# A change to a kernel

A Trainium2 kernel in raw Bass. Each change is traced through the code before it is run; then its result is given, and at the end why.

## The inputs

From the reference program:

~~~python
D_MODEL = 1024
BATCH = 1
SEQ = 256
DEPTH = 2
DN_HEADS = 8
DN_HEAD_DIM = 128
DN_WIDTH = DN_HEADS * DN_HEAD_DIM
DN_CONV = 4
DN_CHUNK = 64
SWA_Q_HEADS = 16
SWA_KV_HEADS = 2
SWA_HEAD_DIM = 64
SWA_GROUP = SWA_Q_HEADS // SWA_KV_HEADS
SWA_WIDTH = SWA_Q_HEADS * SWA_HEAD_DIM
SWA_KV_WIDTH = SWA_KV_HEADS * SWA_HEAD_DIM
WINDOW = 128
SWA_BLOCK = 128
ROPE_THETA = 500000.0
ROPE_DIM = SWA_HEAD_DIM // 4
D_FF = 2816
FFN_CONV = 3
EPS = 1e-6
IN_SIZES = (3 * DN_WIDTH, DN_WIDTH, DN_HEADS, DN_HEADS, SWA_WIDTH, SWA_KV_WIDTH, SWA_KV_WIDTH, D_MODEL, D_MODEL)
IN_TOTAL = 4 * DN_WIDTH + 2 * DN_HEADS + SWA_WIDTH + 2 * SWA_KV_WIDTH + 2 * D_MODEL
ATT_HEADS = 8
ATT_HEAD_DIM = 64
ATT_WIDTH = ATT_HEADS * ATT_HEAD_DIM
IDX_HEADS = 4
IDX_DIM = 64
TOPK_MAX = 256
Q_BLOCK = 128
M_HEADS = 4
M_HEAD_DIM = 128
M_WIDTH = M_HEADS * M_HEAD_DIM
CHUNK = 128
CONV_K = 4
ROPE_THETA_2 = 10000.0
_drawn_inputs = setup_inputs
def setup_inputs(seed=0):
    out = dict(first_inputs(seed))
    for name, value in second_inputs(seed + 1).items():
        if name != "x":
            out[name + "_2"] = value
    return out
def setup_inputs(seed=0):
    import zlib
    import numpy as np
    out = dict(_drawn_inputs(seed))
    spreads = {}
    factors = {'norm_mix': 2.865,
     'dn_norm': 3.683,
     'swa_q_norm': 8.0,
     'swa_k_norm': 8.0,
     'ffn_conv_b': 3.102,
     'ffn1_norm_2': 4.249,
     'mix_norm_2': 2.928,
     'conv_b_2': 25.696,
     'q_norm_2': 8.0,
     'k_norm_2': 8.0,
     'm_norm_2': 6.422,
     'ffn2_norm_2': 6.161}
    for name, (base, spread) in spreads.items():
        noise = np.random.default_rng([zlib.crc32(name.encode()), seed]).standard_normal(out[name].shape)
        drawn = base * np.exp(spread * noise) if base else spread * noise
        out[name] = jnp.asarray(drawn.astype(out[name].dtype))
    for name, factor in factors.items():
        out[name] = (out[name] * factor).astype(out[name].dtype)
    return out
~~~

## The kernel

This version passes the check below. Parts that the changes do not touch are left out, as marked.

~~~python
from contextlib import ExitStack
import numpy as np
import concourse.bass as bass
from concourse import mybir
F32 = mybir.dt.float32
I32 = mybir.dt.int32
F32R = mybir.dt.float32r
ALU = mybir.AluOpType
ACT = mybir.ActivationFunctionType
AXX = mybir.AxisListType.X
P = 128
T = 256
D = 1024
KT = D // P
LAYERS = 2
DFF = 2816
FT = DFF // P
FP = FT // 2
# ... lines 19 to 22 left out
NS = 3
# ... lines 24 to 35 left out
C_ALL = C_COL + 8
# ... lines 37 to 43 left out
    for at, half in ((C_PERM1, 8), (C_PERM2, 32)):
# ... lines 45 to 71 left out
VA = dict(b_ada=0, norm_mix=48, norm_ffn=56, dn_norm=64, swa_q_norm=65, swa_k_norm=66)
VB = dict(dn_conv=0)
VC = dict(ffn_conv=0, ffn_conv_b=66)
# ... lines 75 to 80 stand in the diff
        for i in range(FP + 1):
# ... lines 82 to 97 stand in the diff
        out.append(("s2", l, 0))
        for kind, n in (("aq", 2), ("qi", 1), ("qk", 4), ("vm", 2), ("om", 2), ("out", 4)):
            out.extend((kind, l, i) for i in range(n))
# ... lines 101 to 109 stand in the diff
        if key[0] == "ada":
            n_ada += 1
            M_OF.append(("modulated", n_ada))
        else:
            M[key] = n_m
            n_m += 1
            if key[0] in WHOLE:
                M_OF.append(("multiplied", n_m))
            else:
# ... lines 119 to 125 stand in the diff
        bank = [ctx.enter_context(nc.psum_tensor(f"bank{i}", [P, 512], F32)) for i in range(8)]
        L, B = bank[0:2], bank[2:8]
        LV = [b[:, :].rearrange("p (m t) -> p m t", m=2) for b in L]
        K = sb("constants", P, C_ALL)
# ... lines 130 to 132 left out
        vcol = sb("vcol", P, 8, P)
        heads = sb("heads", P, R_ALL)
        nea = sb("nea", P, 16)
        ccol = sb("ccol", P, KT)
        modc = sb("modc", P, 48)
        scol = sb("scol", P, 16)
# ... lines 139 to 148 left out
        gab = sb("gab", P, KT, T)
        gbb = sb("gbb", P, KT, T)
        swq = sb("swq", P, KT, T)
# ... lines 152 to 157 stand in the diff
            if len(shape) == 2:
                return v.rearrange("p (a b) -> p a b", a=shape[0])
            if len(shape) == 3:
                return v.rearrange("p (a b c) -> p a b c", a=shape[0], b=shape[1])
            return v
        qkv = ar(0, 24, T)
        QM, LL, LO = ar(6144, 4, 4, P), ar(8192, 4, 4, P), ar(10240, 4, 4, P)
        Y, YT, W = ar(12288, 4, 4, P), ar(14336, 4, 4, P), ar(16384, 4, 4, P)
# ... lines 166 to 168 left out
        CV, RV = ar(10240, 2, 512), ar(11264, 2, 512)
# ... lines 170 to 172 left out
        h_low = rounded("h_low", 12288, KT, T)
        WH = [rounded(f"weights_high{i}", 14336 + 4096 * i, KT, T) for i in range(2)]
# ... lines 175 to 181 stand in the diff
        PT = ar(3072, 2, 384)
        atT = ar(12288, KT, T)
        FA, FB = ar(4096, 2, 512), ar(5120, 2, 512)
# ... lines 185 to 191 left out
        IX, IW, IM = zf[:, 0:384], zf[:, 384:768], zf[:, 768:1152]
        IT = zf[:, 1152:1920].rearrange("p (a b) -> p a b", a=2)
        rowst = ar(0, 8, P)
        xin = ar(1024, 2, D)
        crow, hrow = ar(3072, P), ar(3200, P)
# ... lines 197 to 202 left out
        def k(at, n=P):
# ... lines 204 to 206 left out
        ident, ones = k(C_IDENT), k(C_ONES)
        def vc(tile, l, row):
            return vcol[:, VT[tile, l], row:row + 1]
        VT = {(t_, l): (3 * l + t_ if t_ < 3 else 6 + l) for t_ in range(4) for l in range(LAYERS)}
        def bcast(v, n):
            return v.unsqueeze(2).to_broadcast([P, v.shape[1], n])
        def over(v, n):
            return v.unsqueeze(1).to_broadcast([P, n, v.shape[1]])
        def sem(name):
            return ctx.enter_context(nc.semaphore(name))
        inputs_landed = sem("inputs_landed")
        output_stored = sem("output_stored")
        chunk_multiplied = sem("chunk_multiplied")
        start_transposed = sem("start_transposed")
        norm_sum = sem("norm_sum")
        mod_summed = sem("mod_summed")
# ... lines 223 to 242 left out
        m_nums = sem("m_nums")
        m_turned = sem("m_turned")
# ... lines 245 to 250 stand in the diff
        conv_done = sem("conv_done")
        chunk_modulated = sem("chunk_modulated")
        chunk_split = sem("chunk_split")
# ... lines 254 to 272 left out
        x_done = sem("x_done")
# ... lines 274 to 290 left out
        head_factor = sem("head_factor")
# ... lines 292 to 307 left out
        head_normed = sem("head_normed")
# ... lines 309 to 312 left out
        w_landed = [ctx.enter_context(nc.semaphore(f"weights_landed{i}")) for i in range(NS)]
# ... lines 314 to 317 left out
        for n, l, c in xs:
            X0[n, l] = total_x
            x_steps.append([total_x + (u + 1) * c // 4 for u in range(4)])
# ... lines 321 to 326 stand in the diff
                return conv_done, 12 * l + i + 1
            if kind == "qk":
                return conv_done, 24 + 4 * l + i + 1
            if kind in ("swq", "z", "ga", "gb", "aq", "qi", "vm", "om"):
                return in_copied, INC[key]
            if kind in ("dno", "swo"):
                return merged, 8 * l + 4 * (kind == "swo") + i + 1
            if kind == "wo":
                return x_done, X0["wo", l] + 2 * i + 2
            if kind == "out":
                return x_done, X0["out", l] + i + 1
            if kind == "ua":
                return fconv_done, FP * l + i + 1
            fi = {"ul": l, "g1": 2 + 2 * l, "u1": 2 + 2 * l, "g2": 3 + 2 * l, "u2": 3 + 2 * l}[kind]
            if kind[0] == "g":
                return ffn_act, FP * fi + i + 1
            return hidden_ready, FP * fi + i + 1
        INC, n_inc = {}, 0
        for key in chunks:
# ... lines 346 to 348 left out
        by_turn = {r: key for key, r in R.items()}
        block = ctx.enter_context(nc.Block())
        def slot(q):
            return ring[q % NS]
        wname = dict(ua="w_up", ul="w_up", g1="ffn1_w_gate_2", u1="ffn1_w_up_2", g2="ffn2_w_gate_2", u2="ffn2_w_up_2",
                     ud="w_down", d1="ffn1_w_down_2", d2="ffn2_w_down_2", ada="w_ada", dno="w_dn_out", swo="w_swa_out",
                     wo="w_o", out="w_out_2")
        wcol = dict(qkv=0, z=3072, swq=4112, ga=5392, gb=6416, ul=DFF)
# ... lines 357 to 363 stand in the diff
            total[q % NS] += 16 * (len(S1_COLS) if kind == "s1" else len(S2_COLS) if kind == "s2" else 1)
            landed[q] = total[q % NS]
        @block.sync
        def _(sp):
            n_in = [0]
# ... lines 369 to 377 stand in the diff
                    for name, r0 in rows.items():
# ... lines 379 to 392 left out
                        load(rowst[r0:r0 + src.shape[0], VT[tile, l], :], src)
# ... lines 394 to 428 stand in the diff
        @block.tensor
        def _(pe):
            mm, tr = nc.tensor.matmul, nc.tensor.transpose
            cnt = dict(rs=0, rp=0, sc=0, pt=0, pv=0, lot=0)
            def arrive(key):
                q = Q[key]
                pe.wait_ge(w_landed[q % NS], landed[q])
                if key in R and R[key] >= 2:
                    pe.wait_ge(*release(by_turn[R[key] - 2]))
                return slot(q)[:, 0:2 * D].rearrange("p (t n) -> p t n", t=KT)
            def linear3(key, high, low, norm=None):
                n = SI[key]
                wh, wl = WH[n % 2], WL[n % 2]
                pe.wait_ge(chunk_split, n + 1)
# ... lines 443 to 463 left out
            def sum_squares(ni):
                for t in range(KT):
                    if t % 2 == 0:
                        pe.wait_ge(squares_ready, 4 * ni + t // 2 + 1)
                    last = mm(B[4][:, 0:T], ones, tmp[:, t, :], start=(t == 0), stop=(t == KT - 1))
                last.then_inc(norm_sum, 1)
# ... lines 470 to 548 left out
            def ffn(ka, kb, kc, l, ni, fi):
                for i in range(FP + 1):
# ... lines 551 to 556 stand in the diff
                n = SI[kc, l, i]
                pe.wait_ge(chunk_split, n + 1)
                pe.wait_ge(hidden_ready, FP * fi + i + 1)
                wh, wl = (w[n % 2][:, :, :].rearrange("p a b -> p (a b)") for w in (WH, WL))
                for t in range(2):
                    for m in range(KT):
                        o = B[m // 2][:, (m % 2) * T:(m % 2) * T + T]
                        cols = slice(t * D + m * P, t * D + (m + 1) * P)
                        high, low = hidH[:, i % 3, t * T:(t + 1) * T], hidL[:, i % 3, t * T:(t + 1) * T]
                        mm(o, wh[:, cols], high, start=(i == 0 and t == 0 and m % 2 == 0), stop=False, skip_group_check=True)
# ... lines 567 to 577 stand in the diff
            for u, b in enumerate((B[3], B[4], B[5], L[0])):
                for m in range(2):
                    for tt in range(2):
# ... lines 581 to 599 stand in the diff
                        pe.wait_ge(head_squared, n + 1)
# ... lines 601 to 606 stand in the diff
                rope([swq[:, 2 * j:2 * j + 2, :] for j in range(4)] + [kd[:, :, :]], [True] * 5, C_PERM1)
                pe.wait_ge(rope_added, cnt["rp"])
                pe.wait_ge(head_normed, 8 * l + 8)
# ... lines 610 to 698 left out
                for i in range(4):
                    pe.wait_ge(out_squared, 4 * l + i + 1)
                    if i >= 2:
                        pe.wait_ge(out_factor, 4 * l + i - 1)
# ... lines 703 to 708 stand in the diff
                for i in range(4):
# ... lines 710 to 795 left out
        def _(dve):
            v = nc.vector
            count = [0]
            def then(*ins):
                for i in ins:
                    i.then_inc(v_chain, 1)
                count[0] += len(ins)
                dve.wait_ge(v_chain, count[0])
            B5v = B[5][:, :].rearrange("p (c n) -> p c n", c=2)
            made = [0]
            def split(upto):
                while made[0] < min(upto, len(SPLIT)):
                    n = made[0]
                    q = Q[SPLIT[n]]
                    dve.wait_ge(chunk_rounded, n + 1)
                    raw = slot(q)[:, 0:2 * D].rearrange("p (t n) -> p t n", t=KT)
                    v.tensor_tensor(WL[n % 2][:, :, :], raw, WH[n % 2][:, :, :].bitcast(F32), ALU.subtract).then_inc(chunk_split, 1)
                    made[0] += 1
            def modulate(l, i):
# ... lines 815 to 821 stand in the diff
                    if t < KT - 1:
# ... lines 823 to 828 stand in the diff
                for t in range(KT):
                    v.scalar_tensor_tensor(out=(tmp if biased else h)[:, t, :], in0=x[:, t, :], scalar=cols(t), in1=rinv[:, :],
# ... lines 831 to 834 left out
            def conv(key, n, taps, cols, bias):
                dve.wait_ge(chunk_multiplied, M[key] + 1)
# ... lines 837 to 839 left out
                dst = CV[:, n % 2, :].rearrange("p (m t) -> p m t", m=2)
                causal_taps(ps, dst, taps, cols, bias, conv_done)
            def causal_taps(ps, dst, taps, cols, bias, signal):
# ... lines 843 to 845 left out
                for s in range(1, taps):
                    ins = [v.scalar_tensor_tensor(out=dst[:, m, s:T], in0=ps[:, m, 0:T - s], scalar=cols(taps - 1 - s, m),
# ... lines 848 to 917 left out
            def hidden(key, fi, i, act, ahead):
                dve.wait_ge(chunk_multiplied, M[key] + 1)
                if i >= 2:
                    dve.wait_ge(hidden_ready, FP * fi + i - 1)
                v.tensor_tensor(HT[:, i % 2, :], act, L[R[key] % 2][:, :], ALU.mult).then_inc(hid_whole, 1)
                split(ahead)
                dve.wait_ge(hid_rounded, FP * fi + i + 1)
                v.tensor_tensor(hidL[:, i % 3, :], HT[:, i % 2, :], hidH[:, i % 3, :].bitcast(F32), ALU.subtract).then_inc(hidden_ready, 1)
            def gated_ffn(ka, kb, kc, l, fi, name):
                for i in range(FP):
                    split(SI[ka, l, i] + 2)
                    split(SI[kb, l, i] + 2)
                    dve.wait_ge(ffn_act, FP * fi + i + 1)
                    hidden((kb, l, i), fi, i, FA[:, i % 2, :], SI[kb, l, i] + (3 if i else 2))
                split(SI[kc, l, FP - 1] + 2)
                dve.wait_ge(chunk_multiplied, M[kc, l, FP - 1] + 1)
                for m in range(4):
# ... lines 935 to 940 stand in the diff
            ins = []
# ... lines 942 to 975 stand in the diff
                then(v.tensor_tensor(sm2(1, 8), B5v[:, :, 128:136], over(heads[:, R_DTB + 8 * l:R_DTB + 8 * l + 8], 2), ALU.add))
                v.scalar_tensor_tensor(out=sm(2), in0=sm(1), scalar=-1.0, in1=sm(1), op0=ALU.mult, op1=ALU.min).then_inc(d_x, 1)
                vb = VT[1, l]
                for i in range(12):
                    split(SI["qkv", l, i] + 2)
                    conv(("qkv", l, i), 12 * l + i, 4, lambda tap, m: vcol[:, vb, 24 * tap + 2 * i + m:24 * tap + 2 * i + m + 1], None)
                dve.wait_ge(d_e, l + 1)
                then(v.scalar_tensor_tensor(out=sm(3), in0=sm(1), scalar=0.0, in1=sm(3), op0=ALU.max, op1=ALU.add),
# ... lines 984 to 990 stand in the diff
                v.scalar_tensor_tensor(out=sm(7), in0=sm(4), scalar=-1.0, in1=sm(6), op0=ALU.mult, op1=ALU.mult).then_inc(d_coef, 1)
                rope([(swq[:, 2 * j:2 * j + 2, :], vc(0, l, VA["swa_q_norm"]), 2) for j in range(4)]
# ... lines 993 to 996 left out
                def exponents(g):
# ... lines 998 to 1003 left out
                    ins = [v.tensor_tensor(t1, gb_, bcast(gcc[:, c, h0:h0 + 4], P), ALU.subtract)]
# ... lines 1005 to 1049 left out
                for i in range(4):
# ... lines 1051 to 1054 left out
                    ins = v.tensor_tensor(o, o, zbuf[:, 2 * i:2 * i + 2, :], ALU.mult)
# ... lines 1056 to 1060 left out
                for i in range(4):
                    key = ("dno", l, i)
                    dve.wait_ge(chunk_multiplied, M[key] + 1)
                    v.tensor_tensor(mrg[:, 2 * i:2 * i + 2, :], LV[R[key] % 2], gab[:, 2 * i:2 * i + 2, :], ALU.mult).then_inc(merged, 1)
                for i in range(4):
                    key = ("swo", l, i)
                    dve.wait_ge(chunk_multiplied, M[key] + 1)
                    y2 = yb[:, 2 * i:2 * i + 2, :]
                    then(v.tensor_tensor(y2, LV[R[key] % 2], gbb[:, 2 * i:2 * i + 2, :], ALU.mult))
                    v.tensor_tensor(mrg[:, 2 * i:2 * i + 2, :], mrg[:, 2 * i:2 * i + 2, :], y2, ALU.add).then_inc(merged, 1)
                for i in range(4):
                    key = ("wo", l, i)
                    dve.wait_ge(chunk_multiplied, M[key] + 1)
                    for m in range(2):
                        t = 2 * i + m
                        v.scalar_tensor_tensor(out=x[:, t, :], in0=LV[R[key] % 2][:, m, :], scalar=modc[:, 16 + t:17 + t],
                                                   in1=x[:, t, :], op0=ALU.mult, op1=ALU.add).then_inc(x_done, 1)
# ... lines 1078 to 1090 stand in the diff
                        dve.wait_ge(hidden_ready, FP * l + i - 1)
                    fa, fb = FA[:, i % 2, :], FB[:, i % 2, :]
# ... lines 1093 to 1106 stand in the diff
                                               in1=x[:, t, :], op0=ALU.mult, op1=ALU.add).then_inc(x_done, 1)
            for l in range(LAYERS):
# ... lines 1109 to 1112 left out
                dve.wait_ge(chunk_multiplied, M["s2", l, 0] + 1)
# ... lines 1114 to 1133 left out
                for hh in range(4):
                    dve.wait_ge(index_done, 4 * l + hh + 1)
                    b = B[hh % 2]
                    dst = IX if hh == 0 else IT[:, hh % 2, :]
# ... lines 1138 to 1214 left out
        def _(act):
            a_ = nc.scalar.activation
            count = [0]
            def then(*ins):
                for i in ins:
                    i.then_inc(a_chain, 1)
                count[0] += len(ins)
                act.wait_ge(a_chain, count[0])
# ... lines 1223 to 1226 left out
            def split(upto):
                while made[0] < min(upto, len(SPLIT)):
                    n = made[0]
                    q = Q[SPLIT[n]]
                    act.wait_ge(w_landed[q % NS], landed[q])
                    if n >= 2:
                        act.wait_ge(chunk_multiplied, M[SPLIT[n - 2]] + 1)
                    a_(WH[n % 2][:, :, :], slot(q)[:, 0:2 * D].rearrange("p (t n) -> p t n", t=KT), ACT.Copy).then_inc(chunk_rounded, 1)
                    made[0] += 1
# ... lines 1236 to 1263 left out
            def attention(nh, sink):
                def exps(lot):
# ... lines 1266 to 1269 left out
                    for b in range(2):
                        for h4 in range(4):
                            s = SP[:, buf, h4, 0:P] if b == 0 else SP[:, buf, h4, P:3 * P]
                            ins = a_(s, s, ACT.Exp, bias=nm[:, b, h4:h4 + 1], scale=1.0, accum_out=rs[:, b, h4:h4 + 1])
# ... lines 1274 to 1279 left out
                def copies():
                    for _ in range(4):
# ... lines 1282 to 1287 left out
                        if turned[0] % 2 == 0 and turned[0] >= 2:
                            pair = pairs[0]
                            act.wait_ge(head_weighed, 2 * pair + 2)
                            a_(atT[:, pair % (nh // 2), :], L[pair % 2][:, 0:T], ACT.Copy).then_inc(pair_copied, 1)
# ... lines 1292 to 1294 left out
                for lot in range(n):
                    if lot + 1 < n:
                        exps(lot + 1)
# ... lines 1298 to 1304 stand in the diff
                a_(hidH[:, i % 3, :], HT[:, i % 2, :], ACT.Copy).then_inc(hid_rounded, 1)
            def silu_of_gate(key, fi, i):
                split(SI[key] + 3)
                act.wait_ge(chunk_multiplied, M[key] + 1)
# ... lines 1309 to 1316 stand in the diff
            a_(cosr[:, :], tc_, ACT.Sin, bias=col(COL_HPI), scale=-1.0).then_inc(start_a, 1)
            for l in range(LAYERS):
                split(SI["qkv", l, 0] + 1)
                norm(2 * l, 0)
                act.wait_ge(chunk_multiplied, M["s1", l, 0] + 1)
# ... lines 1322 to 1325 left out
                a_(kd[:, :, :], LV[R["s1", l, 0] % 2], ACT.Copy).then_inc(in_copied, 1)
                a_(sm(3), sm(3), ACT.Ln, bias=col(COL_ONE), scale=1.0).then_inc(d_e, 1)
# ... lines 1328 to 1348 left out
                for g in range(4):
# ... lines 1350 to 1357 left out
                    a_(tl, tl, ACT.Exp).then_inc(d_exp, 1)
# ... lines 1359 to 1367 left out
                    rsqrt(ORV[:, i, :], B[i % 2][:, :], 1.0 / P, 0.0, out_factor)
# ... lines 1369 to 1375 stand in the diff
                    a_(FA[:, i % 2, :], FB[:, i % 2, :], ACT.Silu).then_inc(ffn_act, 1)
                    round_hidden("ul", "ud", l, l, i)
                split(SI["ud", l, FP - 1] + 2)
            for l in range(LAYERS):
# ... lines 1380 to 1386 left out
                act.wait_ge(chunk_multiplied, M["s2", l, 0] + 1)
# ... lines 1388 to 1421 left out
                a_(sm(24, 8), sm(24, 8), ACT.Exp).then_inc(m_expd, 1)
# ... lines 1423 to 1431 left out
        def _(pool):
            g_ = nc.gpsimd
            def rope_squares(pieces):
# ... lines 1435 to 1452 stand in the diff
                    for g in range(4):
# ... lines 1454 to 1459 left out
                        g_.tensor_tensor(LO[:, g, :, :], LL[:, g, :, :], over(k(C_LV + s * P), 4), ALU.mult).then_inc(offdiag_ready, 1)
                pool.wait_ge(step_copied, 12 * l + 12)
# ... lines 1462 to 1474 stand in the diff
    for name, value in given.items():
# ... lines 1476 to 1481 left out
~~~

## The check

Each version is built for the chip and then run in the instruction-level simulator with its race detector on. The run must end, and the outputs must be finite and agree with the reference within bounds. A version can fail by a data race, a semaphore race, a deadlock, NaN or inf, wrong values, a read of memory that it has not written, or a refusal by the build. The simulator fills memory that was never written with NaN and refuses most reads of bytes that still belong to an earlier tile. The race detector takes semaphore waits and drains, with what follows from them, as order. Queue order serves between TensorE's matmuls and transposes, except in the row-tile case below; on another engine it does not order a compute instruction's write after an earlier compute instruction's read, whatever the distance. It also counts as data races, when nothing orders them, two engines on one PSUM bank and 32-partition quadrant, reads included; two matmuls from different row tiles of one tiling mode into one bank and quadrant; and two Pool instructions in which different Q7 cores both read or both write the same 16 partitions, the cores being counted from each operand's start partition. A wait on an engine's compute instruction covers its earlier compute instructions. Most reads of SBUF or PSUM bytes last written under another tensor's name are refused, padding included.

## Change 1, to the kernel above

~~~diff
--- before.py
+++ after.py
@@ -75,6 +75,17 @@
 VD = dict(ffn1_norm_2=0, mix_norm_2=8, ffn2_norm_2=16, conv_w_2=24, conv_b_2=56, q_norm_2=64, k_norm_2=65, m_norm_2=66)
 V_ROWS = (67, 96, 88, 70)
 R_ALOG, R_DTB, R_SINK, R_GB, R_ALL = 0, 16, 32, 64, 80
+ADA_V = (4, 5, 6, 7, 0, 1)
+ADR_AFTER = dict(z=2, ga=3, gb=4, swq=5)
+GROUPS = [(l, g) for l in range(LAYERS) for g in range(6)]
+SIDE = [(0, 2), (0, 3)] + [(0, i) for i in range(8, 24)] + [(1, i) for i in range(24)]
+def side_after(chunks):
+    at = {}
+    for l, start, n, j0, j1 in ((0, ("qkv", 0, 0), 23, 2, 18), (0, ("ua", 0, 0), 28, 18, 26), (1, ("qkv", 1, 0), 23, 26, 42)):
+        q0 = chunks.index(start)
+        for j in range(j0, j1):
+            at.setdefault(q0 + (j - j0) * n // (j1 - j0), []).append(j)
+    return at
 def schedule():
     out = []
     def ffn(kind_a, kind_b, kind_d, l, ada=None):
@@ -82,16 +93,19 @@
             if i < FP:
                 out.append((kind_a, l, i))
                 out.append((kind_b, l, i))
-            if ada is not None:
-                out.extend(("ada", ada, 2 * i + m) for m in range(2))
+            elif ada is not None:
+                out.extend(("adr", ada, g) for g in (0, 1))
             if i >= 1:
                 out.append((kind_d, l, i - 1))
     for l in range(LAYERS):
         if l == 0:
-            out.extend(("ada", 0, i) for i in range(24))
+            out.extend(("ada", 0, i) for i in ADA_V)
+            out.extend(("adr", 0, g) for g in (0, 1))
         out.append(("s1", l, 0))
         for kind, n in (("qkv", 12), ("z", 4), ("ga", 4), ("gb", 4), ("swq", 4), ("dno", 4), ("swo", 4), ("wo", 4)):
             out.extend((kind, l, i) for i in range(n))
+            if kind in ADR_AFTER:
+                out.append(("adr", l, ADR_AFTER[kind]))
         ffn("ua", "ul", "ud", l, ada=l + 1 if l + 1 < LAYERS else None)
     for l in range(LAYERS):
         ffn("g1", "u1", "d1", l)
@@ -101,9 +115,11 @@
         ffn("g2", "u2", "d2", l)
     return out
 def build(nc, a, out):
-    chunks = schedule()
+    turns = schedule()
+    chunks = [key for key in turns if key[0] != "adr"]
     Q = {key: q for q, key in enumerate(chunks)}
     unbanked = ("ada", "ud", "d1", "d2")
+    side_at = side_after(chunks)
     M, M_OF, n_m, n_ada = {}, [], 0, 0
     SI, SPLIT, WHOLE = {}, [], ("s1", "s2", "vm", "dno", "swo", "wo", "out")
     for key in chunks:
@@ -119,7 +135,7 @@
                 SI[key] = len(SPLIT)
                 SPLIT.append(key)
                 M_OF.append(("split", len(SPLIT)))
-    R = {key: r for r, key in enumerate(k for k in chunks if k[0] not in unbanked)}
+    R = {key: r for r, key in enumerate(k for k in turns if k[0] not in unbanked)}
     with ExitStack() as ctx:
         def sb(name, *shape, dt=F32):
             return ctx.enter_context(nc.sbuf_tensor(name, list(shape), dt))
@@ -152,6 +168,8 @@
         kd = sb("kd", P, 2, T)
         vtok = sb("vtok", P, 2, P)
         small = sb("small", P, 512)
+        acc = sb("acc", P, 2, D)
+        side = [sb(f"side{i}", P, 2 * D) for i in range(2)]
         def ar(at, *shape):
             n = int(np.prod(shape))
             v = arena[:, at:at + n]
@@ -175,7 +193,6 @@
         WL = [rounded(f"weights_low{i}", 16384 + 4096 * i, KT, T) for i in range(2)]
         hidH, hidL = rounded("hidden_high", 0, 3, 512), rounded("hidden_low", 1536, 3, 512)
         HT = ar(3072, 2, 512)
-        acc = ar(6144, 6 * D)
         HSQ = ar(6144, 8, 512)
         tmp = ar(4096, KT, T)
         SP = ar(0, 2, 4, 384)
@@ -245,6 +262,14 @@
         vector_order = sem("vector_order")
         scalar_order = sem("scalar_order")
         pool_order = sem("pool_order")
+        c_landed = sem("c_landed")
+        c_turned = sem("c_turned")
+        c_col = sem("c_col")
+        c_exp = sem("c_exp")
+        c_ready = sem("c_ready")
+        side_landed = [ctx.enter_context(nc.semaphore(f"side_landed{i}")) for i in range(2)]
+        side_summed = sem("side_summed")
+        mod_ready = sem("mod_ready")
         start_v = sem("start_v")
         squares_ready = sem("squares_ready")
         norm_ready = sem("norm_ready")
@@ -321,6 +346,8 @@
             total_x += c
         def release(key):
             kind, l, i = key
+            if kind == "adr":
+                return mod_ready, GROUPS.index((l, i)) + 1
             if kind in ("s1", "s2"):
                 return in_copied, INC[key]
             if kind == "qkv":
@@ -357,7 +384,7 @@
         wcol2 = dict(aq=0, qi=640, qk=964, vm=1988, om=2500)
         S1_COLS = ((0, 5136, 256), (256, 4096, 16))
         S2_COLS = ((0, 512, 64), (64, 896, 64), (128, 576, 64), (192, 960, 4), (196, 3012, 8))
-        N_IN = 4 + LAYERS * (8 + 1 + 2 + 10) + 4
+        N_IN = 2 + LAYERS * (8 + 1 + 2 + 10) + 4
         landed = {}
         total = [0] * NS
         for q, (kind, _, _) in enumerate(chunks):
@@ -369,9 +396,49 @@
             def load(dst, src):
                 sp.dma_start(dst, src).then_inc(inputs_landed, 16)
                 n_in[0] += 1
-            load(K[:, :], a["shape_constants"])
+            def load_chunk(q):
+                kind, l, i = chunks[q]
+                if q >= NS:
+                    use, n_used = M_OF[q - NS]
+                    if use == "multiplied":
+                        sp.wait_ge(chunk_multiplied, n_used)
+                    elif use == "split":
+                        sp.wait_ge(chunk_split, n_used)
+                    else:
+                        sp.wait_ge(chunk_modulated, n_used)
+                s = slot(q)
+                if kind in ("s1", "s2"):
+                    w = a["w_in" if kind == "s1" else "w_in_2"][l].rearrange("(t p) n -> p t n", p=P)
+                    dst = s[:, :].rearrange("p (t n) -> p t n", t=KT)
+                    for at, c0, n in (S1_COLS if kind == "s1" else S2_COLS):
+                        sp.dma_start(dst[:, :, at:at + n], w[:, :, c0:c0 + n]).then_inc(w_landed[q % NS], 16)
+                    return
+                if kind in ("ud", "d1", "d2"):
+                    w = a[wname[kind]][l].rearrange("(t p) n -> p t n", p=P)
+                    sp.dma_start(s[:, 0:2 * D].rearrange("p (t n) -> p t n", t=2), w[:, 2 * i:2 * i + 2, :]).then_inc(w_landed[q % NS], 16)
+                    return
+                if kind in wcol2:
+                    w, c0 = a["w_in_2"], wcol2[kind]
+                elif kind in ("qkv", "z", "swq", "ga", "gb"):
+                    w, c0 = a["w_in"], wcol[kind]
+                else:
+                    w, c0 = a[wname[kind]], wcol.get(kind, 0)
+                c0 += 256 * i
+                sp.dma_start(s[:, 0:2 * D].rearrange("p (t n) -> p t n", t=KT),
+                             w[l].rearrange("(t p) n -> p t n", p=P)[:, :, c0:c0 + 256]).then_inc(w_landed[q % NS], 16)
+            def load_side(j):
+                l, i = SIDE[j]
+                if j >= 2:
+                    sp.wait_ge(side_summed, j - 1)
+                sp.dma_start(side[j % 2][:, :].rearrange("p (t n) -> p t n", t=KT),
+                             a["w_ada"][l].rearrange("(t p) n -> p t n", p=P)[:, :, 256 * i:256 * i + 256]).then_inc(side_landed[j % 2], 16)
+            sp.dma_start(K[:, :], a["shape_constants"]).then_inc(c_landed, 16)
+            sp.dma_start(crow[0:KT, :], a["c"].rearrange("a (k p) -> (a k) p", p=P)).then_inc(c_landed, 16)
+            for q in range(NS):
+                load_chunk(q)
             load(xin[:, :, :], a["x"][0].rearrange("(b p) d -> p b d", p=P))
-            load(crow[0:KT, :], a["c"].rearrange("a (k p) -> (a k) p", p=P))
+            load_side(0)
+            load_side(1)
             load(posi[:, :], a["positions"])
             for l in range(LAYERS):
                 for tile, rows in ((0, VA), (1, VB), (2, VC), (3, VD)):
@@ -394,35 +461,10 @@
             for at, name, n in ((R_ALOG, "dn_a_log", 16), (R_DTB, "dn_dt_bias", 16), (R_SINK, "swa_sinks", 32), (R_GB, "gate_b_2", 16)):
                 load(hrow[0:1, at:at + n], a[name].rearrange("(o l) n -> o (l n)", o=1))
             assert n_in[0] == N_IN, n_in
-            for q, (kind, l, i) in enumerate(chunks):
-                if q >= NS:
-                    use, n_used = M_OF[q - NS]
-                    if use == "multiplied":
-                        sp.wait_ge(chunk_multiplied, n_used)
-                    elif use == "split":
-                        sp.wait_ge(chunk_split, n_used)
-                    else:
-                        sp.wait_ge(chunk_modulated, n_used)
-                s = slot(q)
-                if kind in ("s1", "s2"):
-                    w = a["w_in" if kind == "s1" else "w_in_2"][l].rearrange("(t p) n -> p t n", p=P)
-                    dst = s[:, :].rearrange("p (t n) -> p t n", t=KT)
-                    for at, c0, n in (S1_COLS if kind == "s1" else S2_COLS):
-                        sp.dma_start(dst[:, :, at:at + n], w[:, :, c0:c0 + n]).then_inc(w_landed[q % NS], 16)
-                    continue
-                if kind in ("ud", "d1", "d2"):
-                    w = a[wname[kind]][l].rearrange("(t p) n -> p t n", p=P)
-                    sp.dma_start(s[:, 0:2 * D].rearrange("p (t n) -> p t n", t=2), w[:, 2 * i:2 * i + 2, :]).then_inc(w_landed[q % NS], 16)
-                    continue
-                if kind in wcol2:
-                    w, c0 = a["w_in_2"], wcol2[kind]
-                elif kind in ("qkv", "z", "swq", "ga", "gb"):
-                    w, c0 = a["w_in"], wcol[kind]
-                else:
-                    w, c0 = a[wname[kind]], wcol.get(kind, 0)
-                c0 += 256 * i
-                sp.dma_start(s[:, 0:2 * D].rearrange("p (t n) -> p t n", t=KT),
-                             w[l].rearrange("(t p) n -> p t n", p=P)[:, :, c0:c0 + 256]).then_inc(w_landed[q % NS], 16)
+            for q in range(NS, len(chunks)):
+                load_chunk(q)
+                for j in side_at.get(q, ()):
+                    load_side(j)
             sp.wait_ge(final_copied, 4)
             sp.dma_start(out[0].rearrange("(b p) d -> p b d", p=P), xin2[:, :, :]).then_inc(output_stored, 16)
             sp.wait_ge(output_stored, 16)
@@ -551,6 +593,9 @@
                     if i < FP:
                         linear3((ka, l, i), h_high, h_low, norm=ni if i == 0 else None)
                         linear3((kb, l, i), h_high, h_low)
+                    elif ka == "ua" and l + 1 < LAYERS:
+                        mod_reduce(l + 1, 0)
+                        mod_reduce(l + 1, 1)
                     if i >= 1:
                         down(kc, l, i - 1, fi)
             def down(kc, l, i, fi):
@@ -567,11 +612,25 @@
                         mm(o, wh[:, cols], low, start=False, stop=False, skip_group_check=True)
                         last = mm(o, wl[:, cols], high, start=False, stop=(i == FP - 1 and t == 1), skip_group_check=True)
                 last.then_inc(chunk_multiplied, 1)
+            def mod_reduce(l, g):
+                n = GROUPS.index((l, g))
+                if n < 2:
+                    pe.wait_ge(chunk_modulated, 6)
+                if n == 0:
+                    pe.wait_ge(side_summed, 2)
+                if n >= 2:
+                    pe.wait_ge(side_summed, 4 * n - 2)
+                if R["adr", l, g] >= 2:
+                    pe.wait_ge(*release(by_turn[R["adr", l, g] - 2]))
+                for m in range(KT):
+                    last = mm(L[R["adr", l, g] % 2][:, m:m + 1], acc[:, n % 2, m * P:(m + 1) * P], ones[:, 0:1], start=True, stop=True)
+                last.then_inc(mod_summed, 1)
+            pe.wait_ge(c_landed, 32)
+            tr(L[1][:, 0:KT], crow[0:KT, :], ident[0:KT, 0:KT]).then_inc(c_turned, 1)
             pe.wait_ge(inputs_landed, 16 * N_IN)
             for v in range(8):
                 n = V_ROWS[v % 3] if v < 6 else V_ROWS[3]
                 tr(B[v // 4][:, (v % 4) * P:(v % 4) * P + n], rowst[0:n, v, :], ident[0:n, 0:n])
-            tr(B[2][:, 0:KT], crow[0:KT, :], ident[0:KT, 0:KT])
             mm(B[2][:, P:P + R_ALL], ones[0:1, :], hrow[0:1, 0:R_ALL], start=True, stop=True)
             pe.wait_ge(start_v, 1)
             mm(B[2][:, T:2 * T], ones[0:1, :], posf[0:1, :], start=True, stop=True).then_inc(start_transposed, 1)
@@ -581,19 +640,17 @@
                         last = tr(b[:, m * T + tt * P:m * T + (tt + 1) * P], xin[:, tt, (2 * u + m) * P:(2 * u + m + 1) * P], ident)
                 last.then_inc(start_transposed, 1)
             for l in range(LAYERS):
+                sum_squares(2 * l)
                 if l == 0:
-                    pe.wait_ge(start_v, 4)
-                sum_squares(2 * l)
-                pe.wait_ge(chunk_modulated, 24 * (l + 1))
-                for m in range(48):
-                    last = mm(B[5][:, m:m + 1], acc[:, m * P:(m + 1) * P], ones[:, 0:1], start=True, stop=True)
-                last.then_inc(mod_summed, 1)
+                    mod_reduce(0, 0)
+                    mod_reduce(0, 1)
                 special("s1", l, 2 * l)
                 for i in range(12):
                     linear3(("qkv", l, i), h_high, h_low)
                 for kind in ("z", "ga", "gb"):
                     for i in range(4):
                         linear3((kind, l, i), h_high, h_low)
+                    mod_reduce(l, ADR_AFTER[kind])
                 for i in range(4):
                     linear3(("swq", l, i), h_high, h_low)
                     for n in (8 * l + 2 * i, 8 * l + 2 * i + 1):
@@ -601,6 +658,7 @@
                         if n >= 2:
                             pe.wait_ge(head_factor, n - 1)
                         mm(B[n % 2][:, :], ones, HSQ[:, n % 8, :], start=True, stop=True).then_inc(head_sum_done, 1)
+                mod_reduce(l, ADR_AFTER["swq"])
                 pe.wait_ge(d_glog, l + 1)
                 glog = sm2(0, 8)
                 mm(B[5][:, 0:16], k(C_TRIU), sm(0), start=True, stop=True).then_inc(decay_sums, 1)
@@ -703,6 +761,7 @@
                     mm(B[i % 2][:, :], ones, OSQ[:, i, :], start=True, stop=True).then_inc(osum_done, 1)
                 pe.wait_ge(out_factor, 4 * l + 4)
                 pe.wait_ge(in_copied, INC["swq", l, 3])
+                pe.wait_ge(mod_ready, 6 * l + 6)
                 attention(16, swq, lambda hh: hh // 8, lambda hh, tt: vtok[:, tt, 64 * (hh // 8):64 * (hh // 8) + 64])
                 pe.wait_ge(out_normed, l + 1)
                 pe.wait_ge(pair_copied, cnt["pv"] // 2)
@@ -815,7 +874,7 @@
                 q = Q["ada", l, i]
                 dve.wait_ge(w_landed[q % NS], landed[q])
                 w = slot(q)[:, 0:2 * D].rearrange("p (t n) -> p t n", t=KT)
-                dst = acc[:, 256 * i:256 * i + 256]
+                dst = acc[:, i // 4, 256 * (i % 4):256 * (i % 4) + 256]
                 then(v.tensor_scalar(dst, w[:, 0, :], ccol[:, 0:1], None, ALU.mult))
                 for t in range(1, KT):
                     ins = v.scalar_tensor_tensor(out=dst, in0=w[:, t, :], scalar=ccol[:, t:t + 1], in1=dst, op0=ALU.mult, op1=ALU.add)
@@ -823,6 +882,15 @@
                         then(ins)
                     else:
                         ins.then_inc(chunk_modulated, 1)
+            def modulation(l, g):
+                n, va = GROUPS.index((l, g)), VT[0, l]
+                dve.wait_ge(mod_summed, n + 1)
+                cols = modc[:, KT * g:KT * g + KT]
+                v.tensor_tensor(cols, L[R["adr", l, g] % 2][:, 0:KT], vcol[:, va, KT * g:KT * g + KT], ALU.add).then_inc(mod_ready, 1)
+                if g in (1, 4):
+                    at, w0 = (0, 48) if g == 1 else (8, 56)
+                    dve.wait_ge(mod_ready, n + 1)
+                    then(v.scalar_tensor_tensor(out=scol[:, at:at + KT], in0=cols, scalar=1.0, in1=vcol[:, va, w0:w0 + KT], op0=ALU.add, op1=ALU.mult))
             def scale(ni, cols, biased):
                 dve.wait_ge(x_done, x_steps[ni][3])
                 dve.wait_ge(norm_factor, ni + 1)
@@ -935,6 +1003,15 @@
                     xx = x[:, 2 * m:2 * m + 2, :]
                     v.scalar_tensor_tensor(out=xx, in0=B[m][:, :].rearrange("p (m t) -> p m t", m=2), scalar=0.5, in1=xx,
                                                op0=ALU.mult, op1=ALU.add).then_inc(x_done, 1)
+            dve.wait_ge(c_turned, 1)
+            v.tensor_copy(ccol[:, :], L[1][:, 0:KT]).then_inc(c_col, 1)
+            dve.wait_ge(c_exp, 1)
+            then(v.tensor_scalar_add(modc[:, 0:KT], modc[:, 0:KT], 1.0))
+            then(v.reciprocal(modc[:, 0:KT], modc[:, 0:KT]))
+            v.tensor_tensor(ccol[:, :], ccol[:, :], modc[:, 0:KT], ALU.mult).then_inc(c_ready, 1)
+            dve.wait_ge(c_ready, 1)
+            for i in ADA_V[0:2]:
+                modulate(0, i)
             dve.wait_ge(inputs_landed, 16 * N_IN)
             v.tensor_copy(posf[0:1, :], posi[:, :]).then_inc(start_v, 1)
             dve.wait_ge(start_transposed, 1)
@@ -942,34 +1019,28 @@
             for n in range(8):
                 r = V_ROWS[n % 3] if n < 6 else V_ROWS[3]
                 ins.append(v.tensor_copy(vcol[:, n, 0:r], B[n // 4][:, (n % 4) * P:(n % 4) * P + r]))
-            ins.append(v.tensor_copy(ccol[:, :], B[2][:, 0:KT]))
             ins.append(v.tensor_copy(heads[:, :], B[2][:, P:P + R_ALL]))
             ins.append(v.tensor_scalar(ta, B[2][:, T:2 * T], col(COL_INV), None, ALU.mult))
             then(*ins)
             v.tensor_scalar(tb_, ta, float(1 / (2 * np.pi)), 12582912.0, ALU.mult, ALU.add).then_inc(start_v, 1)
+            for u, b in enumerate((B[3], B[4], B[5], L[0])):
+                dve.wait_ge(start_transposed, u + 2)
+                v.tensor_copy(x[:, 2 * u:2 * u + 2, :], b[:, :].rearrange("p (m t) -> p m t", m=2)).then_inc(x_done, 1)
             dve.wait_ge(start_v, 2)
             then(v.tensor_scalar(tb_, tb_, 12582912.0, None, ALU.subtract))
             then(v.scalar_tensor_tensor(out=ta, in0=tb_, scalar=-6.28125, in1=ta, op0=ALU.mult, op1=ALU.add))
             then(v.scalar_tensor_tensor(out=ta, in0=tb_, scalar=-(2 * np.pi - 6.28125), in1=ta, op0=ALU.mult, op1=ALU.add))
             then(v.tensor_scalar(ta, ta, 3.1415925, -3.1415925, ALU.min, ALU.max))
             v.scalar_tensor_tensor(out=tc_, in0=ta, scalar=-1.0, in1=ta, op0=ALU.mult, op1=ALU.max).then_inc(start_v, 1)
-            for u, b in enumerate((B[3], B[4], B[5], L[0])):
-                dve.wait_ge(start_transposed, u + 2)
-                v.tensor_copy(x[:, 2 * u:2 * u + 2, :], b[:, :].rearrange("p (m t) -> p m t", m=2)).then_inc(x_done, 1)
             dve.wait_ge(start_a, 1)
-            then(v.tensor_scalar_add(modc[:, 0:KT], modc[:, 0:KT], 1.0), v.tensor_scalar(nea[:, :], nea[:, :], -1.0, None, ALU.mult))
-            then(v.reciprocal(modc[:, 0:KT], modc[:, 0:KT]))
-            v.tensor_tensor(ccol[:, :], ccol[:, :], modc[:, 0:KT], ALU.mult).then_inc(start_v, 1)
-            dve.wait_ge(start_v, 4)
+            then(v.tensor_scalar(nea[:, :], nea[:, :], -1.0, None, ALU.mult))
+            for i in ADA_V[2:]:
+                modulate(0, i)
             for l in range(LAYERS):
                 va = VT[0, l]
                 if l == 0:
-                    for i in range(24):
-                        modulate(0, i)
-                dve.wait_ge(mod_summed, l + 1)
-                then(v.tensor_tensor(modc[:, :], B[5][:, 0:48], vcol[:, va, 0:48], ALU.add))
-                then(v.scalar_tensor_tensor(out=scol[:, 0:8], in0=modc[:, 8:16], scalar=1.0, in1=vcol[:, va, 48:56], op0=ALU.add, op1=ALU.mult),
-                     v.scalar_tensor_tensor(out=scol[:, 8:16], in0=modc[:, 32:40], scalar=1.0, in1=vcol[:, va, 56:64], op0=ALU.add, op1=ALU.mult))
+                    modulation(0, 0)
+                    modulation(0, 1)
                 split(SI["qkv", l, 0] + 1)
                 scale(2 * l, lambda t: scol[:, t:t + 1], True)
                 dve.wait_ge(chunk_multiplied, M["s1", l, 0] + 1)
@@ -984,7 +1055,9 @@
                      v.tensor_scalar_add(sm(4), sm(4), 1.0))
                 v.tensor_tensor(sm2(0, 8), sm2(3, 8), over(nea[:, 8 * l:8 * l + 8], 2), ALU.mult).then_inc(d_glog, 1)
                 then(v.reciprocal(sm(4), sm(4)))
-                split(SI["swq", l, 3] + 1)
+                for kind in ("z", "ga", "gb", "swq"):
+                    split(min(SI[kind, l, 3] + 2, SI["swq", l, 3] + 1))
+                    modulation(l, ADR_AFTER[kind])
                 dve.wait_ge(decay_sums, l + 1)
                 v.tensor_copy(sm(5), B[5][:, 0:16]).then_inc(d_gcc, 1)
                 dve.wait_ge(d_egc, l + 1)
@@ -1078,13 +1151,7 @@
                 split(SI["ua", l, 0] + 2)
                 scale(2 * l + 1, lambda t: scol[:, 8 + t:9 + t], True)
                 vf = VT[2, l]
-                for i in range(FP + 1):
-                    if l == 0:
-                        for m in range(2):
-                            if i >= 1:
-                                modulate(1, 2 * i - 2 + m)
-                    if i == FP:
-                        break
+                for i in range(FP):
                     split(SI["ul", l, i] + 2)
                     dve.wait_ge(chunk_multiplied, M["ua", l, i] + 1)
                     if i >= 2:
@@ -1093,14 +1160,14 @@
                     causal_taps(LV[R["ua", l, i] % 2], fb.rearrange("p (m t) -> p m t", m=2), 3,
                                 lambda tap, m: vcol[:, vf, FT * tap + 2 * i + m:FT * tap + 2 * i + m + 1],
                                 lambda m: vcol[:, vf, 66 + 2 * i + m:67 + 2 * i + m], fconv_done)
-                    if l and i:
+                    if i:
                         split(SI["ul", l, i] + 3)
                     dve.wait_ge(ffn_act, FP * l + i + 1)
-                    hidden(("ul", l, i), l, i, fa, SI["ul", l, i] + (3 if i and l else 2))
+                    hidden(("ul", l, i), l, i, fa, SI["ul", l, i] + (3 if i else 2))
                 split(SI["ud", l, FP - 1] + 1)
-                if l == 0:
-                    for m in range(2):
-                        modulate(1, 2 * FP + m)
+                if l + 1 < LAYERS:
+                    modulation(l + 1, 0)
+                    modulation(l + 1, 1)
                 dve.wait_ge(chunk_multiplied, M["ud", l, FP - 1] + 1)
                 for t in range(KT):
                     v.scalar_tensor_tensor(out=x[:, t, :], in0=B[t // 2][:, (t % 2) * T:(t % 2) * T + T], scalar=modc[:, 40 + t:41 + t],
@@ -1298,7 +1365,7 @@
                     copies()
                 lots[0] += n
             def round_hidden(kb, kc, l, fi, i):
-                split(SI[kb, l, i] + (3 if i and (kb != "ul" or l) else 2))
+                split(SI[kb, l, i] + (3 if i else 2))
                 act.wait_ge(hid_whole, FP * fi + i + 1)
                 if i >= 3:
                     act.wait_ge(chunk_multiplied, M[kc, l, i - 3] + 1)
@@ -1309,8 +1376,9 @@
                 if i >= 2:
                     act.wait_ge(hidden_ready, FP * fi + i - 1)
                 a_(FA[:, i % 2, :], L[R[key] % 2][:, :], ACT.Silu).then_inc(ffn_act, 1)
+            act.wait_ge(c_col, 1)
+            a_(modc[:, 0:KT], ccol[:, :], ACT.Exp, scale=-1.0).then_inc(c_exp, 1)
             act.wait_ge(start_v, 2)
-            then(a_(modc[:, 0:KT], ccol[:, :], ACT.Exp, scale=-1.0))
             a_(nea[:, :], heads[:, R_ALOG:R_ALOG + 16], ACT.Exp).then_inc(start_a, 1)
             act.wait_ge(start_v, 3)
             then(a_(sinr[:, :], ta, ACT.Sin))
@@ -1369,7 +1437,7 @@
                 attention(16, True)
                 norm(2 * l + 1, 24, ahead=SI["ua", l, 0] + 2)
                 for i in range(FP):
-                    split(SI["ul", l, i] + (3 if i and l else 2))
+                    split(SI["ul", l, i] + (3 if i else 2))
                     act.wait_ge(fconv_done, FP * l + i + 1)
                     if i >= 2:
                         act.wait_ge(hidden_ready, FP * l + i - 1)
@@ -1435,18 +1503,39 @@
                 for j, src, n in pieces:
                     pool.wait_ge(in_copied, n)
                     g_.tensor_tensor(RSQ[:, j, :].rearrange("p (m t) -> p m t", m=2), src, src, ALU.mult).then_inc(rope_squared, 1)
+            pooled = [0]
+            def then(*ins):
+                for i in ins:
+                    i.then_inc(pool_order, 1)
+                pooled[0] += len(ins)
+                pool.wait_ge(pool_order, pooled[0])
+            def side_sum(j):
+                n = GROUPS.index((SIDE[j][0], SIDE[j][1] // 4))
+                pool.wait_ge(side_landed[j % 2], 16 * (j // 2 + 1))
+                if n >= 2:
+                    pool.wait_ge(mod_summed, n - 1)
+                w = side[j % 2][:, :].rearrange("p (t n) -> p t n", t=KT)
+                then(*[g_.tensor_tensor(w[:, u:u + 4, :], w[:, u:u + 4, :], bcast(ccol[:, u:u + 4], 256), ALU.mult) for u in (0, 4)])
+                then(g_.tensor_tensor(w[:, 0:4, :], w[:, 0:4, :], w[:, 4:8, :], ALU.add))
+                then(g_.tensor_tensor(w[:, 0:2, :], w[:, 0:2, :], w[:, 2:4, :], ALU.add))
+                c0 = 256 * (SIDE[j][1] % 4)
+                g_.tensor_tensor(acc[:, n % 2, c0:c0 + 256], w[:, 0, :], w[:, 1, :], ALU.add).then_inc(side_summed, 1)
+            pool.wait_ge(c_ready, 1)
+            side_sum(0)
+            side_sum(1)
             for l in range(LAYERS):
                 for i in range(16):
+                    side_sum(2 + 24 * l + i)
                     if i < 8:
                         n = 8 * l + i
                         pool.wait_ge(silu_done, 12 * l + i + 1)
                         qq = qkv[:, 2 * i:2 * i + 2, :]
                         g_.tensor_tensor(HSQ[:, i, :].rearrange("p (m t) -> p m t", m=2), qq, qq, ALU.mult).then_inc(head_squared, 1)
-                    else:
-                        n = 8 * l + i - 8
-                        pool.wait_ge(head_factor, n + 1)
-                        qq = qkv[:, 2 * i - 16:2 * i - 14, :]
-                        g_.tensor_tensor(qq, qq, RV[:, n % 2, :].rearrange("p (m t) -> p m t", m=2), ALU.mult).then_inc(head_normed, 1)
+                for n in range(8 * l, 8 * l + 8):
+                    i = n % 8
+                    pool.wait_ge(head_factor, n + 1)
+                    qq = qkv[:, 2 * i:2 * i + 2, :]
+                    g_.tensor_tensor(qq, qq, RV[:, n % 2, :].rearrange("p (m t) -> p m t", m=2), ALU.mult).then_inc(head_normed, 1)
                 pool.wait_ge(chunk_multiplied, M["swq", l, 3] + 1)
                 rope_squares([(j, swq[:, 2 * j:2 * j + 2, :], INC["swq", l, j]) for j in range(4)] + [(4, kd[:, :, :], INC["s1", l, 0])])
                 for s in range(LEVELS):
@@ -1462,13 +1551,16 @@
                 for i in range(4):
                     o = oT[:, 2 * i:2 * i + 2, :]
                     g_.tensor_tensor(OSQ[:, i, :].rearrange("p (m t) -> p m t", m=2), o, o, ALU.mult).then_inc(out_squared, 1)
+                if l + 1 < LAYERS:
+                    for j in range(18, 26):
+                        side_sum(j)
             for l in range(LAYERS):
                 pool.wait_ge(chunk_multiplied, M["om", l, 1] + 1)
                 rope_squares([(0, swq[:, 0:2, :], INC["aq", l, 0]), (1, swq[:, 2:4, :], INC["aq", l, 1]), (3, kd[:, :, :], INC["s2", l, 0])])
 def kernel(**inputs):
     import concourse.bacc as bacc
     from concourse.bass_utils import run_bass_kernel_spmd
-    nc = bacc.Bacc("TRN2", target_bir_lowering=False, num_devices=1)
+    nc = bacc.Bacc("TRN2", target_bir_lowering=False, num_devices=1, dynamic_dma_scratch_size=1024)
     arrays, aps = {}, {}
     given = {n: np.ascontiguousarray(v) for n, v in inputs.items()}
     given["shape_constants"] = shape_constants()
~~~

### Trace

1. Hunks in order.
- Constants: `ADA_V`, `ADR_AFTER`, `GROUPS`, `SIDE`, `side_after`; they place 40 of the 42 side loads among the chunk loads.
- `schedule`: only six "ada" chunks stay in the ring; "adr" turns are added. `chunks` drops them, `R` counts them, so they take an L bank.
- Buffers: `acc` becomes its own [P, 2, D] tensor; `side` is two [P, 2048] tensors; the arena `acc` goes.
- Semaphores: `c_landed`, `c_turned`, `c_col`, `c_exp`, `c_ready`, `side_landed[2]`, `side_summed`, `mod_ready`. `release` gains "adr".
- Sync: `load_chunk`, `load_side`; constants, c and the first three chunks load early; `N_IN` drops by 2.
- Tensor: `mod_reduce` into an L bank; the c transpose moves to L[1].
- Vector: `modulate` indexing, `modulation`, early ccol work, x copies moved, layer 1's ada work removed from layer 0's FFN loop.
- Scalar: early Exp of ccol; split counts lose their layer-0 exception.
- Pool: `then`, `side_sum`, and `head_normed` moved into a second loop.
- Build: `dynamic_dma_scratch_size=1024`.

2. Is the start-up chain ordered? Sync loads K and c, 32 on `c_landed`; PE waits 32 and transposes into `L[1][:, 0:KT]`, `c_turned` 1. Vector copies to ccol (`c_col` 1). Scalar waits `c_col` 1 and writes modc 0:8 (`c_exp` 1). Vector waits `c_exp`, adds 1, reciprocal, multiplies, `c_ready` 1, with `then` waits between. Pool and Vector both wait `c_ready` 1 before using ccol. The removed `start_v` 4 has no remaining printed waiter; the Scalar waits for 2 and 3 still have their three increments. Closed.

3. Do the group sums fill `acc` before it is read? `ADA_V` 4..7 fill `acc[:, 1, 0:1024]`, and 0, 1 fill `acc[:, 0, 0:512]`. `SIDE[0..1]` = (0,2), (0,3) fill columns 512 to 1023 of acc 0. `mod_reduce(0,0)` waits `chunk_modulated` 6 and `side_summed` 2. For n = 2 the wait is `side_summed` 4·2−2 = 6, covering j = 0..5, and j = 2..5 are (0,8..11), group 2. For n = 5 it is 18; for n = 11 it is 42, the length of `SIDE`. All counts agree.

4. Are the L turns safe? R gives adr(0,0) 0, adr(0,1) 1, s1 2. Bank L[0] last held x piece 3; the `sum_squares(0)` before `mod_reduce` waits on squares whose producer lines are left out. L[1] was read by the ccol copy, and `chunk_modulated` 6 comes after that copy on Vector through `c_ready`. Later tenants wait `mod_ready` n+1, which Vector's add out of L raises. The eight matmuls of a reduce each use `start=True` on separate columns with nothing accumulating, so the cleared bits do no harm, by the Trainium skill's PSUM page. Closed.

5. Can Vector and PE block each other round z? Vector does `split(SI["z",0,3] + 2)`, which makes the split of ga0 too, then `modulation(0, 2)` waits `mod_summed` 3. PE reaches `mod_reduce(0, 2)` straight after z3, before ga. ga1 needs `mod_ready` 3 from that modulation. No cycle between these two alone.

6. Are the Pool operands legal? All are SBUF fp32 from partition 0, so each core keeps its own 16 partitions. The two products touch disjoint halves of `w`; `then` waits before each add. No PSUM operand. The final add raises `side_summed` itself. Closed.

7. Does the Sync queue ever wait for something that needs a chunk later on the same queue? q0 is the index of ("qkv",0,0): six ada and s1 come first, so q0 = 7. Offsets from q0: qkv 0..11, z 12..15, ga 16..19. Side j goes after chunk q0 + (j−2)·23//16:
- j=2 at 0, j=3 at 1, j=4 at 2, j=5 at 4;
- j=10 at 8·23//16 = 11;
- j=11 at 207//16 = 12;
- j=12 at 230//16 = 14;
- j=17 at 345//16 = 21.

First trip: j=2 waits `side_summed` 1, which `side_sum(0)` gives from `c_ready` and `side_landed`. Fine.

Middle: j=10 after qkv11 waits `side_summed` 9, that is `side_sum(8)`, group (0,14//4) = 3, needing `mod_summed` 2; Pool before it needs `silu_done` 6, from qkv chunks already loaded. j=11 after z0 waits 10, `side_sum(9)`, again group 3, with `silu_done` 7. Fine.

8. j=12 is issued after `load_chunk(q0 + 14)`, which is z2. `sp.wait_ge(side_summed, j - 1)` asks for 11, so `side_sum(0..10)` must all be done. `SIDE[10]` is (0, 16): index 2 is (0,8), index 10 is eight further. 16//4 = 4, so n = 4 and Pool executes `pool.wait_ge(mod_summed, n - 1)` with 3.

`mod_summed` gets one increment per `mod_reduce`: (0,0) makes 1, (0,1) makes 2, (0,2) makes 3. PE runs `mod_reduce(l, ADR_AFTER[kind])` after all four `linear3(("z", l, i), ...)`. z3 is chunk q0 + 15.

9. Could z3 land some other way? `load_chunk` is the only loader, and the loop is `for q in range(NS, len(chunks)): load_chunk(q)` followed by `for j in side_at.get(q, ()): load_side(j)` on one engine. While Sync waits for 11, chunk q0 + 15 is not issued. z3 is split from `slot(q)` only after `w_landed[q % NS]` reaches `landed[q]`, and PE waits for `chunk_split` of z3. PE therefore cannot leave the z loop.

The circle: Sync at `side_summed` 11 ← Pool at `mod_summed` 3 ← PE at z3's weights ← Sync. `side_summed` has no other increment than `side_sum`, and `mod_summed` none but `mod_reduce`. Timing does not matter.

10. Remaining places. Layer 1 repeats it: j=36 sits at offset 14 and waits 35, `side_sum(34)`, (1,16), n = 10, `mod_summed` 9, after layer 1's z3. The ua window holds j = 18..25, groups 6 and 7, needing `mod_summed` 5 and 6, both past by then; no circle there. The SBUF total cannot be formed, as the arena and other buffer lines are left out; the change adds 24 KiB per partition and cuts the scratch to 1024. No printed DMA is issued from Pool, so nothing printed needs the descriptor rings.

11. Weighing: start-up, bank turns and `acc` counts close. The circle of steps 8 and 9 is certain on every schedule and is met during layer 0's z chunks. No earlier race was found in the printed lines. The forecast is a hang.

Verdict before the run: it deadlocks (chance of passing: 3 in 100).

### Result

The version deadlocked.

~~~text
DeadlockException: Deadlock detected!
simulate(): machine quiescent with 22 timeline(s) still parked — deadlock:
  core 0 I-1702: parked on SemWait { wait: SyncWait { sync_type: semaphore, id: 145, ant_name: Some("chunk_split"), wait_mode: sem_ge_imm, wait_value: Some(16), wait_reg: None }, receive_overhead_ns: 12 }
  core 0 I-174: parked on SemWait { wait: SyncWait { sync_type: semaphore, id: 138, ant_name: Some("side_summed"), wait_mode: sem_ge_imm, wait_value: Some(11), wait_reg: None }, receive_overhead_ns: 0 }
  core 0 I-18044: parked on SemWait { wait: SyncWait { sync_type: semaphore, id: 180, ant_name: Some("chunk_rounded"), wait_mode: sem_ge_imm, wait_value: Some(16), wait_reg: None }, receive_overhead_ns: 7 }
[cut]
~~~

## Trying a fix

Steps 8 and 9 found it: I-174 is parked on `side_summed` 11, I-1702 on `chunk_split` 16 and I-18044 on `chunk_rounded` 16, both z3's; the rest is cut. Group 4's third load must follow z3's; stretching both layers' windows supplies that.

~~~diff
--- before.py
+++ after.py
@@ -82,5 +82,5 @@
 def side_after(chunks):
     at = {}
-    for l, start, n, j0, j1 in ((0, ("qkv", 0, 0), 23, 2, 18), (0, ("ua", 0, 0), 28, 18, 26), (1, ("qkv", 1, 0), 23, 26, 42)):
+    for l, start, n, j0, j1 in ((0, ("qkv", 0, 0), 28, 2, 18), (0, ("ua", 0, 0), 28, 18, 26), (1, ("qkv", 1, 0), 28, 26, 42)):
         q0 = chunks.index(start)
         for j in range(j0, j1):
~~~

Side 12 moves from offset 14 to 17, behind ga1, and side 16, which needs `mod_summed` 4, to 24, behind ga3 at 19. Side 17 goes to 26, still ahead of swq3, so `mod_reduce(0, 5)` gets its 18 sums; layer 1 matches. Scalar's look-ahead in left-out lines likely stays within these margins. A race or a space fault that the hang hid remains the main risk. Chance of passing: 72 in 100.

The patched version passed the check.

The pass bears out the cause: the patch cures the cycle in both layers and adds no wait. It gives up some lead, as most side loads issue later. The patched version was not run on a chip. Group 4's third load "must follow z3's" only while `mod_reduce(0, 2)` stays behind z3; a reduce placed early enough before z3 would also break the circle. Scalar's look-ahead was a guess, and the layer 1 number was not tested alone. The hang could not have hidden a lack of space, since the failing version had already been built and was running.

## Why change 1 failed

The rule comes from the code: one in-order issuing stream must not wait on something that needs its own later load. Before the change, the ring waits in Sync's chunk loop named only uses of chunks already issued, and no side load stood in that queue. A chip would hang too (not run): the Trainium skill's hang page lists unsatisfiable waits, and its DMA page puts the wait on the issuing sequencer before dispatch.

The trace in hindsight. Steps 8 and 9 decided it, and the message bears them out at both ends; Pool's park is not visible in the cut text. Step 10's repeat in layer 1 holds by the arithmetic but was not reached in the failing run; the patch moves it too, and the patched version ran past it. Step 4's closing of L[0] leaned on a left-out producer of the squares, and step 10 left the space total open; that the simulator ran shows the build accepted the space. The trace named no second fault, and the patched version's run showed none.

To carry over. When side loads join an ordered load queue, take each load's wait back through its consumer to every load that it needs, and check that none of them stands later on the same queue.
